# A change to a kernel

A Trainium2 kernel in raw Bass for eight cores. Each change is traced through the code before it is run; then its result is given, and at the end why.

## The inputs

From the reference program:

~~~python
D_MODEL = 2048
BATCH = 1
SEQ = 512
DEPTH = 1
D_MIX = D_MODEL
D_ATTN = D_MIX // 2
D_CONV = D_MIX - D_ATTN
ATTN_HEAD_DIM = 64
ATTN_VALUE_DIM = 2 * ATTN_HEAD_DIM
N_ATTN_HEADS = D_ATTN // ATTN_VALUE_DIM
QK_COLS = N_ATTN_HEADS * 2 * ATTN_HEAD_DIM
V_COLS = N_ATTN_HEADS * ATTN_VALUE_DIM
GLU_COLS = 2 * D_CONV
D_IN_PROJ = 2 * QK_COLS + V_COLS + GLU_COLS
CONV_WIDTH = 31
QUERY_BLOCK = 128
REL_BUCKETS = 32
REL_MAX_EXACT = REL_BUCKETS // 2
REL_MAX_DISTANCE = 128
PEER_HEADS = 8
PEER_N_KEYS = 128
PEER_N_EXPERTS = PEER_N_KEYS * PEER_N_KEYS
PEER_KEY_DIM = 256
PEER_HALF_DIM = PEER_KEY_DIM // 2
PEER_TOPK = 16
PEER_TOKEN_BLOCK = 128
LN_EPS = 1e-5
DEEPNORM_ALPHA = (2.0 * DEPTH) ** 0.25
DEEPNORM_BETA = (8.0 * DEPTH) ** -0.25
kernel_name = "hybrid_diffattn_conformer_peer_deepnorm"
_drawn_inputs = setup_inputs
def setup_inputs(seed: int = 0) -> dict:
    key = jax.random.key(seed)
    ks = jax.random.split(key, 24)
    f32 = jnp.float32
    nrm = lambda k, shape: jax.random.normal(k, shape, f32)
    L = DEPTH
    return {
        "x": nrm(ks[0], (BATCH, SEQ, D_MODEL)),
        "w_in": nrm(ks[1], (L, D_MODEL, D_IN_PROJ)) * D_MODEL ** -0.5,
        "b_glu": 0.02 * nrm(ks[2], (L, GLU_COLS)),
        "conv_w": nrm(ks[3], (L, CONV_WIDTH, D_CONV)) * CONV_WIDTH ** -0.5,
        "conv_b": 0.02 * nrm(ks[4], (L, D_CONV)),
        "conv_ln_g": 1.0 + 0.02 * nrm(ks[5], (L, D_CONV)),
        "conv_ln_b": 0.02 * nrm(ks[6], (L, D_CONV)),
        "lambda_q1": 0.1 * nrm(ks[7], (L, ATTN_HEAD_DIM)),
        "lambda_k1": 0.1 * nrm(ks[8], (L, ATTN_HEAD_DIM)),
        "lambda_q2": 0.1 * nrm(ks[9], (L, ATTN_HEAD_DIM)),
        "lambda_k2": 0.1 * nrm(ks[10], (L, ATTN_HEAD_DIM)),
        "subln_g": 1.0 + 0.02 * nrm(ks[11], (L, ATTN_VALUE_DIM)),
        "rel_bias": 0.1 * nrm(ks[12], (REL_BUCKETS, N_ATTN_HEADS)),
        "w_out": nrm(ks[13], (L, D_MIX, D_MODEL)) * (D_MIX ** -0.5) * DEEPNORM_BETA,
        "ln1_g": 1.0 + 0.02 * nrm(ks[14], (L, D_MODEL)),
        "ln1_b": 0.02 * nrm(ks[15], (L, D_MODEL)),
        "peer_wq": nrm(ks[16], (L, D_MODEL, PEER_HEADS * PEER_KEY_DIM)) * D_MODEL ** -0.5,
        "peer_keys": nrm(ks[17], (L, PEER_HEADS, 2, PEER_N_KEYS, PEER_HALF_DIM)) * PEER_HALF_DIM ** -0.5,
        "peer_u": nrm(ks[18], (L, PEER_N_EXPERTS, D_MODEL)) * D_MODEL ** -0.5,
        "peer_v": nrm(ks[19], (L, PEER_N_EXPERTS, D_MODEL)) * DEEPNORM_BETA,
        "ln2_g": 1.0 + 0.02 * nrm(ks[20], (L, D_MODEL)),
        "ln2_b": 0.02 * nrm(ks[21], (L, D_MODEL)),
    }
def setup_inputs(seed=0):
    import zlib
    import numpy as np
    out = dict(_drawn_inputs(seed))
    spreads = {}
    factors = {'b_glu': 2.91,
     'conv_ln_g': 2.832,
     'conv_ln_b': 3.117,
     'lambda_q2': 3.453,
     'lambda_k2': 5.172,
     'ln2_g': 8.247,
     'ln2_b': 7.945,
     'lambda_q1': 3.561,
     'lambda_k1': 4.627,
     'subln_g': 2.932}
    for name, (base, spread) in spreads.items():
        noise = np.random.default_rng([zlib.crc32(name.encode()), seed]).standard_normal(out[name].shape)
        drawn = base * np.exp(spread * noise) if base else spread * noise
        out[name] = __import__('jax').numpy.asarray(drawn.astype(out[name].dtype))
    for name, factor in factors.items():
        out[name] = (out[name] * factor).astype(out[name].dtype)
    return out
~~~

## The kernel

This version passes the check below. Parts that the changes do not touch are left out, as marked.

~~~python
import math
from contextlib import ExitStack
import numpy as np
import concourse.bass as bass
from concourse import mybir
from concourse.alu_op_type import AluOpType as ALU
F32 = mybir.dt.float32
F32R = mybir.dt.float32r
U32 = mybir.dt.uint32
ACT = mybir.ActivationFunctionType
AX_X = mybir.AxisListType.X
CORES = 8
P = 128
T = 512
OWN = T // CORES
D = 2048
KT = D // P
CB = 512
# ... lines 19 to 31 left out
TOPK = 16
# ... lines 33 to 37 left out
QK_COLS = HEADS * 2 * DH
V_COL0 = 2 * QK_COLS
GLU_COL0 = V_COL0 + HEADS * 2 * DH
BV = OWN - 1 + T
HALF = D // 2
LAST_CUTS = (0, CB, CB + CB // 2, HALF)
LK, UK = 4, 2
RAW_SLOTS = 6
HI_SLOTS = 6
KEY_SLOTS = 4
SLOT_BYTES = LK * 512 * 4
LATE_KEY_SLOTS = 2
ROOMS = RAW_SLOTS + KEY_SLOTS + 6 + LATE_KEY_SLOTS
BLOCK_UNITS = KT // UK
LOADS = ("KGGGGG" * 2 + "KGG" + "GQ" * 4 + "K" + "QQKQQKKK" + "O" * 5 + "XOXVVXVVXVVVVOO" + "A" * 8 + "W" * 16)
UNITS = len(LOADS) * LK // UK
def query_tile(r):
    return (0, 8, 4, 12)[r // 2] + r % 2 * UK
def value_part(n):
    return n // 2 % 2, n // 4 * 2 + n % 2
def at(kind, n):
    return 2 * [l for l, k in enumerate(LOADS) if k == kind][n // 2] + n % 2
def unit(u):
    return LOADS[u // 2], 2 * LOADS[:u // 2].count(LOADS[u // 2]) + u % 2
U_WQ = at("W", 0)
WIDE = [u for u in range(UNITS) if unit(u)[0] in "GKX"]
# ... lines 64 to 71 left out
CONV_BANK, LOGIT_BANK, TURN_BANK = 4, 6, 7
PX_BANKS = (0, 1)
PX_KEPT = 8
PV_BANK = 7
AT_BANK = 6
ACC = (5, 4, 3, 2)
X1_BANKS = (6, 7, 0, 1)
LN_BANK = 3
QP_BANKS = (0, 1)
# ... lines 81 to 89 stand in the diff
GATES_LATER = 3
FIRST_ROWS = 4
FIRST_LATE = U_WQ + 12
def bucket_ranges():
    out = [[] for _ in range(BUCKETS)]
    for n in range(T):
        b = n
        if n >= MAX_EXACT:
            b = MAX_EXACT + int(math.log(n / MAX_EXACT) / math.log(MAX_DISTANCE / MAX_EXACT) * (BUCKETS - MAX_EXACT))
            b = min(b, BUCKETS - 1)
        out[b].append(n)
    return [(o[0], o[-1]) if o else None for o in out]
def follow(kind, n):
# ... lines 103 to 109 stand in the diff
    slots = []
    for l in range(UNITS // 2):
        slots.append(min(range(ROOMS), key=lambda s: free[s]))
        free[slots[-1]] = 2 * l + 1
# ... lines 114 to 125 stand in the diff
    def __call__(self, ins):
        self.total += 1
        return ins.then_inc(self.sem, 1)
# ... lines 129 to 135 stand in the diff
    top = [BASE]
    def place(name, shape, dt, at=None):
        size = (int(np.prod(shape[1:])) * 4 + 31) // 32 * 32
        if at is None:
            at = top[0]
            top[0] += size
        assert at + size <= END, (name, at + size - END)
        return nc.alloc_sbuf_tensor_at(name, shape, dt, offset=at), at, at + size
    def fixed(name, shape, dt):
        return place(name, shape, dt)[0]
    actT, ACTT = place("actT", [P, KT, 2, T], F32R)[:2]
    RAW = place("rows", [P, RAW_SLOTS, LK, CB], F32)[1]
    hi, HI, HI_END = place("hi", [P, HI_SLOTS, UK, CB], F32R)
    kT, KT_AT, _ = place("kT", [P, HEADS, T], F32)
    pT_hi, PT, _ = place("pT_hi", [P, T // P, HEADS * OWN], F32R)
    pT_lo, _, PT_END = place("pT_lo", [P, T // P, HEADS * OWN], F32R)
    qs, MISC, _ = place("qs", [P, CB], F32)
    glu_raw = fixed("glu_raw", [CONV_T, 2, CB], F32)
# ... lines 154 to 156 left out
    x_tail, X_TAIL, MOMENTS_END = place("x_tail", [P, KT, TAIL], F32)
    MOMENTS = X_TAIL + KT * OWN * 4
    mixT = place("mixT", [P, KT, OWN], F32, X_TAIL)[0]
    ex, EX, EX_END = place("ex", [P, 2, T], F32)
    bias_t, BIAS, BIAS_END = place("bias_t", [P, 2, T], F32)
# ... lines 162 to 165 left out
    pars = fixed("pars", [P, CT * CH_PAR + HALO + 1 + T], F32)
# ... lines 167 to 169 left out
    pad_s = pars[:, CT * CH_PAR + HALO + 1:CT * CH_PAR + HALO + 1 + T]
# ... lines 171 to 176 left out
    conv_mu, e_ = place("conv_mu", [P, OWN], F32, MISC + CB * 4)[0::2]
# ... lines 178 to 187 left out
    x_rest, e_ = place("x_rest", [P, KT, REST], F32, KT_AT)[0::2]
    assert e_ <= PT_END
# ... lines 190 to 195 left out
    assert e_ <= EX_END
    PX = ACTT + (KEY_SLOTS + LATE_KEY_SLOTS) * SLOT_BYTES
    pxT = place("pxT", [P, PX_KEPT, HEADS * OWN], F32, PX)[0]
    homes = ([RAW + n * SLOT_BYTES for n in range(RAW_SLOTS)] + [ACTT + n * SLOT_BYTES for n in range(KEY_SLOTS)]
             + [MISC, KT_AT, KT_AT + SLOT_BYTES, QBLK, EX]
             + [ACTT + (KEY_SLOTS + n) * SLOT_BYTES for n in range(LATE_KEY_SLOTS)] + [PT + SLOT_BYTES])
    assert MISC + SLOT_BYTES <= PR_END and EX + SLOT_BYTES <= BIAS_END and QBLK + SLOT_BYTES <= CONV_END
    assert KT_AT + 2 * SLOT_BYTES <= PT
    raw = [place(f"raw{n}", [P, LK, CB], F32, home)[0] for n, home in enumerate(homes)]
    raw_low = [place(f"raw_low{n}", [P, LK, CB], F32R, home)[0] for n, home in enumerate(homes)]
    x1T = place("x1T", [P, KT, OWN], F32, HI)[0]
    x1 = place("x1", [P, D], F32, HI + 2 * UK * CB * 4)[0]
    gb2, e_ = place("gb2", [P, 2, HALF], F32, HI + 4 * UK * CB * 4)[0::2]
    assert e_ <= HI_END and wide_before(at("X", 2)) % HI_SLOTS == 2 and wide_before(at("X", 4)) % HI_SLOTS == 4
    keysT = place("keysT", [P, 2 * PH, NK], F32, PX + SLOT_BYTES)[0]
    gb1 = place("gb1", [P, 2, HALF], F32, PT)[0]
    junk = place("junk", [P, D], F32, PT)[0]
    assert PT + 2 * SLOT_BYTES == PT_END
# ... lines 214 to 221 left out
    assert e_ + 4 * 32 <= PX + SLOT_BYTES
    assert HI + KT * OWN * 4 == HI + UK * CB * 4
    sq_junk, e_ = place("sq_junk", [P, HEADS // 2, P], F32, HI + UK * CB * 4)[0::2]
    attn, e_ = place("attn", [P, DC // 2], F32, e_)[0::2]
    assert e_ <= HI + 2 * UK * CB * 4
    qs2 = place("qs2", [P, 2, CB], F32, HI + UK * CB * 4)[0]
# ... lines 228 to 235 left out
    pick_f, e_ = place("pick_f", [P, 2, TOPK], F32, e_)[0::2]
    ij, e_ = place("ij", [P, 2, TOPK], F32, e_)[0::2]
    name_f, e_ = place("name_f", [P, TOPK], F32, e_)[0::2]
    gate, e_ = place("gate", [P, SLOTS], F32, e_)[0::2]
    gsum, e_ = place("gsum", [P, 2], F32, e_)[0::2]
    idx, e_ = place("idx", [P, SLOTS], U32, e_)[0::2]
    dots, e_ = place("dots", [P, SLOTS], F32, e_)[0::2]
    gelu, e_ = place("gelu", [P, SLOTS], F32, e_)[0::2]
    assert e_ <= MOMENTS_END
# ... lines 245 to 250 stand in the diff
    with ctx:
# ... lines 252 to 260 stand in the diff
        unit_used = sem("unit_used")
        par_in = sem("par_in")
        consts = sem("consts")
        bv_built, bias_out = sem("bv_built"), sem("bias_out")
        bias_ok = sem("bias_ok")
        bias_in = [sem(f"bias_in{s}") for s in range(2)]
        lam_step, lam_exp = sem("lam_step"), sem("lam_exp")
        kT_ok, kT_late = sem("kT_ok"), sem("kT_late")
        glu_out, gate_sig = sem("glu_out"), sem("gate_sig")
        glu_step = sem("glu_step")
# ... lines 271 to 295 left out
        def wait_low(eng, u):
            eng.wait_ge(unit_lo, wide_before(u) + 1)
# ... lines 298 to 305 left out
        def unit_rows(u, slots):
            l, k0 = u * UK // LK, u * UK % LK
            return slots[slot_of[l]][:, k0:k0 + UK, :]
        def unit_raw(u):
            return unit_rows(u, raw)
        def unit_low(u):
            return unit_rows(u, raw_low)
        block = ctx.enter_context(nc.Block())
        @block.sync
        def _(sp):
            def source(l):
                if LOADS[l] == "X":
                    return x_loads[LOADS[:l].count("X")]
                return weights[l - LOADS[:l].count("X")]
            def load(l):
                s = slot_of[l]
                if load_before[l] is not None:
                    sp.wait_ge(unit_used, 2 * load_before[l] + 2)
                elif homes[s] == MISC:
# ... lines 325 to 349 stand in the diff
            store_half(sp, 0)
            sp.wait_ge(y_out, 6 * 16)
        @block.gpsimd
        def _(pool):
            nc.gpsimd.memset(ident[:, :], 0.0).then_inc(consts, 1)
            nc.gpsimd.memset(ones[:, :], 1.0).then_inc(consts, 1)
            nc.gpsimd.memset(pair_sum[:, :], 0.0).then_inc(consts, 1)
            nc.gpsimd.iota(iota_top[:, :], pattern=[[1, TOPK]], base=0, channel_multiplier=0,
                           allow_small_or_imprecise_dtypes=True).then_inc(consts, 1)
# ... lines 359 to 370 left out
            def last_columns():
                pool.wait_ge(gb2_in, 16)
                pool.wait_ge(y_z, 1)
                cols = slice(LAST_CUTS[2], HALF)
# ... lines 375 to 377 left out
            def gather(table, slots, arrived, j):
                s = j % len(slots)
                if j < len(slots):
                    pool.wait_ge(unit_used, 2 * max(l for l in range(UNITS // 2) if slot_of[l] == slots[s]) + 2)
                nc.gpsimd.indirect_dma_start(row_buffer(slots[s]), None, table[0],
                                             bass.IndirectOffsetOnAxis(idx[:, j:j + 1], 0)).then_inc(arrived[s], 16)
            def gather_u(j):
                if j % TOPK == 0 and j or j == 1:
                    pool.wait_ge(idx_ok, j // TOPK + 1)
                if j >= len(u_slots):
                    pool.wait_ge(dot_ok, j - len(u_slots) + 1)
                gather(peer_u, u_slots, u_in, j)
            def gather_v(j):
# ... lines 391 to 396 stand in the diff
            pool.wait_ge(idx_first, 1)
            gather_u(0)
            gather_v(0)
            for j in range(1, FIRST_ROWS):
                gather_u(j)
            u, v = FIRST_ROWS, 1
            while v < SLOTS:
                if u < SLOTS:
                    gather_u(u)
                    u += 1
                ready = u - 1 if u < SLOTS else SLOTS
                for _ in range(min(2, ready - v)):
                    gather_v(v)
                    v += 1
# ... lines 411 to 423 stand in the diff
                if n >= HI_SLOTS:
# ... lines 425 to 431 stand in the diff
                act.wait_ge(rest_in[i], 16)
                kts = slice(*PARTS[i])
                nc.scalar.activation(actT[:, kts, 0, 0:REST], x_rest[:, kts, :], ACT.Copy).then_inc(rest_hi, 1)
            def keep_keys(n, heads):
                act.wait_ge(unit_used, at("K", n) + 1)
                for h in heads:
                    nc.scalar.activation(kT[:, h, :], psum[:, K_BANKS[h % 4], :], ACT.Copy).then_inc(kT_ok, 1)
            def keep_glu(i, part):
                act.wait_ge(unit_used, at("G", (2 * i + part + 1) * BLOCK_UNITS - 1) + 1)
                if i:
                    act.wait_ge(glu_t, part + 1)
                nc.scalar.activation(glu_raw[:, part, :], psum[0:CONV_T, GLU_BANKS[2 * i + part], :], ACT.Copy).then_inc(glu_out, 1)
# ... lines 444 to 451 left out
            def keep_queries(b):
                act.wait_ge(unit_used, at("Q", b * BLOCK_UNITS + BLOCK_UNITS - 1) + 1)
                if b:
                    act.wait_ge(q_t, 1)
                nc.scalar.activation(qs[:, :], psum[:, Q_BANKS[b], :], ACT.Copy, scale=DH ** -0.5).then_inc(qs_ok, 1)
            def conv_mean():
                act.wait_ge(cl_sum, 1)
                nc.scalar.activation(conv_mu[:, :], psum[:, CONV_BANK, 0:OWN], ACT.Copy, scale=1.0 / DC).then_inc(cl_mu, 1)
# ... lines 460 to 470 left out
            def load_bias(h):
                for m in range(2):
                    act.dma_start(bias_t[m * OWN:(m + 1) * OWN, h % 2, :],
                                  bass.AP(bias_rows, h * BV, [[1, OWN], [1, T]])).then_inc(bias_in[h % 2], 16)
# ... lines 475 to 487 left out
            def keep_map(h):
                act.wait_ge(p_ps, h + 1)
                nc.scalar.activation(pT_hi[:, :, h * OWN:(h + 1) * OWN], psum[:, TURN_BANK, 0:4 * OWN].rearrange("p (k t) -> p k t", k=4),
                                     ACT.Copy).then_inc(p_hi, 1)
            def keep_px(n):
# ... lines 493 to 495 left out
                else:
                    act.wait_ge(unit_used, at("X", 2 * b + 1) + 1)
                if n >= PX_KEPT:
                    act.wait_ge(unit_used, at("V", 4 * (b - 2) + 3) + 1)
                nc.scalar.activation(pxT[:, n % PX_KEPT, :], psum[:, PX_BANKS[n % len(PX_BANKS)], :], ACT.Copy).then_inc(px_ok, 1)
            def head_squares():
                nc.scalar.activation(ms[:, 0:1], rsum[:, 0:1], ACT.Sqrt).then_inc(ms_ok, 1)
                act.wait_ge(ms_ok, 1)
                act.wait_ge(unit_used, at("V", KT - 1) + 1)
# ... lines 505 to 509 left out
            def keep_attn():
                act.wait_ge(attn_t, 1)
                nc.scalar.activation(mixT[:, 0:HEADS, :], psum[:, AT_BANK, :].rearrange("p (k t) -> p k t", k=HEADS),
                                     ACT.Copy, scale=sub_g).then_inc(mix_attn, 1)
            def load_residual():
                act.wait_ge(unit_used, at("X", 3) + 1)
                act.dma_start(x1[:, HALF:D], x_own).then_inc(own_in, 16)
            def load_last_norm():
                act.wait_ge(unit_used, at("X", 5) + 1)
                act.dma_start(gb2[:, :, :], gb_second).then_inc(gb2_in, 16)
            def load_first_norm():
                act.wait_ge(unit_used, at("X", 7) + 1)
                act.dma_start(gb1[:, :, :], gb_first).then_inc(gb1_in, 16)
            def load_sub_keys():
                act.wait_ge(unit_used, at("V", KT - 1) + 1)
# ... lines 525 to 528 left out
            def last_norm():
# ... lines 530 to 533 left out
                cols = slice(LAST_CUTS[2], HALF)
                nc.scalar.activation(y[:, cols], psum[:, ACC[1], LAST_CUTS[2] - CB:HALF - CB], ACT.Identity,
                                     scale=y_own[2][:, :], bias=y_own[3][:, :]).then_inc(y_z, 1)
            def keep_x1T(b):
                act.wait_ge(x1_t, b + 1)
                both = x1T[:, :, :].rearrange("p (h b k) t -> p b k h t", h=2, b=2)
                nc.scalar.activation(both[:, b, :, :, :], psum[:, X1_BANKS[b], :].rearrange("p (k h t) -> p k h t", k=4, h=2),
                                     ACT.Copy).then_inc(x1T_ok, 1)
            def x1_copy():
                act.wait_ge(ln_y, 2)
                act.wait_ge(x1_t, 2)
                nc.scalar.activation(x1[OWN:P, HALF:D], x1[OWN:P, 0:HALF], ACT.Copy).then_inc(x1_twin, 1)
                nc.scalar.activation(x1[0:OWN, HALF:D], x1[OWN:P, 0:HALF], ACT.Copy).then_inc(x1_twin, 1)
                act.wait_ge(x1_twin, 2)
                nc.scalar.activation(x1[OWN:P, 0:HALF], x1[0:OWN, 0:HALF], ACT.Copy).then_inc(x1_twin, 1)
            def keep_queries2(g):
                act.wait_ge(unit_used, U_WQ + (g + 1) * BLOCK_UNITS)
                nc.scalar.activation(qs2[:, g % 2, :], psum[:, ACC[g], :], ACT.Copy).then_inc(qs2_ok, 1)
# ... lines 552 to 555 left out
            def load_parameters():
                for dst, src in ((rel_t[:, :], rel_bias_t), (lam_in[:, :, :], lam_rows), (pars[:, :], par)):
                    act.dma_start(dst, src).then_inc(par_in, 16)
# ... lines 559 to 562 left out
            def then(kind, n, task, *args):
                after[at(kind, n)].append(lambda: task(*args))
            def when_used(kind, n, task, *args):
                after[follow(kind, n)].append(lambda: task(*args))
            then("G", 1, load_parameters)
            then("G", 10, store_bias)
            then("G", 11, lambda_exp)
            when_used("G", 7, keep_glu, 0, 0)
            when_used("K", 2, gate_sigmoid, 0)
            when_used("K", 3, first_biases)
            when_used("G", 15, keep_glu, 0, 1)
            then("G", 27, keep_glu, 1, 0)
# ... lines 575 to 617 left out
            for u in range(UNITS):
                window_parts(u, tail_high, rest_high)
                if u in WIDE:
                    high(u)
                for task in after.get(u, ()):
# ... lines 623 to 629 left out
                        gate_exp(g)
            nc.scalar.activation(ms[:, 1:2], ms[:, 0:1], ACT.Sqrt)
            last_norm()
            store_half(act, 1)
        @block.tensor
        def _(pe):
            def parts(u):
                return hi[:, wide_before(u) % HI_SLOTS, :, :], unit_low(u)
            def key_unit(u, r):
# ... lines 639 to 646 stand in the diff
                        for n, (wi, ai) in enumerate(PRODUCTS):
                            last = nc.tensor.matmul(psum[:, K_BANKS[c], :], w[wi][:, kk, c * P:(c + 1) * P], actT[:, kt, ai, :],
                                                    start=(kt == 0 and n == 0), stop=(kt == KT - 1 and n == 2))
                last.then_inc(unit_used, 1)
            def key_pair_unit(u, pair, r):
                w = [p.rearrange("p j (h c) -> p (j h) c", h=2) for p in parts(u)]
                for kk in range(2 * UK):
                    kt = r * 2 * UK + kk
                    for c in range(2):
                        if kt == 0:
                            pe.wait_ge(kT_ok, 2 * pair + c + 1)
                        for n, (wi, ai) in enumerate(PRODUCTS):
                            last = nc.tensor.matmul(psum[:, K_BANKS[2 * pair + c], :], w[wi][:, kk, c * P:(c + 1) * P], actT[:, kt, ai, :],
                                                    start=(kt == 0 and n == 0), stop=(kt == KT - 1 and n == 2))
                last.then_inc(unit_used, 1)
            def glu_unit(u, b, r):
# ... lines 663 to 670 stand in the diff
                        last = nc.tensor.matmul(psum[0:CONV_T, GLU_BANKS[b], :], actT[:, kt, ai, T - CONV_T:T], w[wi][:, kk, :],
                                                start=(kt == 0 and n == 0), stop=(kt == KT - 1 and n == 2))
                last.then_inc(unit_used, 1)
            def own_unit(u, kt0, bank, lhs, first, end):
                w = unit_raw(u)
                l = u * UK // LK
                pe.wait_ge(raw_in[slot_of[l]], 16 * slot_of[:l + 1].count(slot_of[l]))
                for kk in range(UK):
                    last = nc.tensor.matmul(psum[kk * OWN:(kk + 1) * OWN, bank, :], lhs(kt0 + kk), w[:, kk, :], start=first, stop=end)
# ... lines 680 to 687 stand in the diff
            def map_unit(u, b, r):
                if r % 2 == 0:
                    return
                if b == 0:
                    pe.wait_ge(p_lo, HEADS)
                for c in range(4):
                    n = 4 * b + c
                    bank = PX_BANKS[n % len(PX_BANKS)]
                    if n >= len(PX_BANKS):
                        pe.wait_ge(px_ok, n - len(PX_BANKS) + 1)
                    for kk in range(LK):
                        v = u - 1 + kk // UK
                        wide = (hi[:, wide_before(v) % HI_SLOTS, kk % UK, c * P:(c + 1) * P], unit_low(v)[:, kk % UK, c * P:(c + 1) * P])
                        for m, (wi, ai) in enumerate(PRODUCTS):
                            last = nc.tensor.matmul(psum[:, bank, :], wide[wi], (pT_hi, pT_lo)[ai][:, kk, :],
                                                    start=(kk == 0 and m == 0), stop=(kk == LK - 1 and m == 2))
                            if c == 3 and m == 2 and kk % UK == UK - 1:
# ... lines 705 to 707 left out
            def value_unit(u, b, r):
                w = unit_raw(u)
                l = u * UK // LK
# ... lines 711 to 715 left out
                pe.wait_ge(raw_in[slot_of[l]], 16 * slot_of[:l + 1].count(slot_of[l]))
                for kk in range(UK):
                    kt = r * UK + kk
                    if b == 0:
                        pe.wait_ge(px_ok, kt + 1)
                    for c in range(4):
                        h = 4 * b + c
                        last = nc.tensor.matmul(psum[c % 2 * OWN:(c % 2 + 1) * OWN, PV_BANK, h // 2 * P:(h // 2 + 1) * P],
                                                pxT[:, kt % PX_KEPT, h * OWN:(h + 1) * OWN], w[:, kk, c * P:(c + 1) * P],
                                                start=False, stop=(kt == KT - 1 and h >= HEADS - 2))
                last.then_inc(unit_used, 1)
            def rows_unit(u, part, b, r):
                w = unit_raw(u)
                l = u * UK // LK
# ... lines 730 to 734 left out
                pe.wait_ge(raw_in[slot_of[l]], 16 * slot_of[:l + 1].count(slot_of[l]))
# ... lines 736 to 739 left out
            def wq_unit(u, i, r):
                if i == 0:
                    pe.wait_ge(x1T_ok, r // 4 + 1)
                own_unit(u, query_tile(r), ACC[i], lambda kt: x1T[:, kt, :], r == 0, r == BLOCK_UNITS - 1)
# ... lines 744 to 771 left out
            def turn_maps(h):
# ... lines 773 to 777 left out
                for k in range(T // P):
# ... lines 779 to 817 left out
            def then(kind, n, task, *args):
                after[at(kind, n)].append(lambda: task(*args))
            then("K", 2, glu_transposes, 0, 0)
            then("G", 19, glu_transposes, 0, 1)
            then("G", 27, glu_transposes, 1, 0)
# ... lines 823 to 856 left out
            for u in range(UNITS):
                if u == 0:
                    pe.wait_ge(first_lo, 1)
                elif u in WIDE:
                    wait_low(pe, u)
                kind, n = unit(u)
                if kind == "G":
                    glu_unit(u, n // BLOCK_UNITS, n % BLOCK_UNITS)
                elif kind == "K" and n < BLOCK_UNITS:
                    key_unit(u, n)
                elif kind == "K":
                    key_pair_unit(u, (n - BLOCK_UNITS) // 4, n % 4)
                elif kind == "Q":
                    query_unit(u, n // BLOCK_UNITS, n % BLOCK_UNITS)
                elif kind == "X":
                    map_unit(u, n // 2, n)
                elif kind == "V":
                    value_unit(u, *value_part(n))
                elif kind == "W":
                    wq_unit(u, n // BLOCK_UNITS, n % BLOCK_UNITS)
                else:
                    rows_unit(u, "OA".index(kind), n // CT, n % CT)
# ... lines 879 to 881 left out
            def add_rows(j):
                pe.wait_ge(spread_ok, j + 1)
                pe.wait_ge(v_in[j % len(v_slots)], 16 * (j // len(v_slots) + 1))
                for b in range(2):
                    for h in range(2):
                        last = nc.tensor.matmul(psum[h * OWN:(h + 1) * OWN, ACC[b], :], spread[:, j % SPREADS, :],
                                                row_buffer(v_slots[j % len(v_slots)])[:, (2 * h + b) * CB:(2 * h + b + 1) * CB],
# ... lines 889 to 900 left out
            pe.wait_ge(x1_twin, 3)
            for b in range(2):
                for h in range(2):
                    nc.tensor.matmul(psum[h * OWN:(h + 1) * OWN, ACC[b], :], alpha_id[:, 0:OWN],
                                     x1[0:OWN, (2 * h + b) * CB:(2 * h + b + 1) * CB], start=True, stop=False)
            for j in range(SLOTS):
                add_rows(j)
                if j == SLOTS - 3:
                    keep_clock(10, QP_BANKS[0])
# ... lines 910 to 924 stand in the diff
            def tail_low(i):
                dve.wait_ge(tail_hi, i + 1)
                kts = slice(*PARTS[i])
                nc.vector.tensor_tensor(actT[:, kts, 1, REST:T], x_tail[:, kts, :], actT[:, kts, 0, REST:T].bitcast(F32),
                                        ALU.subtract).then_inc(tail_lo, 1)
            def rest_low(i):
                dve.wait_ge(rest_hi, i + 1)
                kts = slice(*PARTS[i])
                nc.vector.tensor_tensor(actT[:, kts, 1, 0:REST], x_rest[:, kts, :], actT[:, kts, 0, 0:REST].bitcast(F32),
                                        ALU.subtract).then_inc(rest_lo, 1)
            def bias_by_distance():
                dve.wait_ge(par_in, PARAMS)
                nc.vector.memset(bv[:, 0:OWN - 1], MASKED)
                nc.vector.tensor_copy(bv[:, OWN - 1:OWN - 1 + MAX_EXACT], rel_t[:, 0:MAX_EXACT])
                for b, span in enumerate(bucket_ranges()):
                    if b >= MAX_EXACT and span:
                        n = span[1] - span[0] + 1
                        last = nc.vector.tensor_copy(bv[:, OWN - 1 + span[0]:OWN - 1 + span[0] + n],
                                                     bass.AP(rel_t, b, [[BUCKETS, HEADS], [0, n]]))
# ... lines 944 to 949 left out
            def map_signs():
                dve.wait_ge(lam_exp, 1)
                nc.vector.tensor_tensor(neg_lam[:, :], lam_s[:, 1:2], lam_s[:, 0:1], ALU.subtract).then_inc(lam_step, 1)
# ... lines 953 to 958 left out
            def glu_value(i):
                half = slice(4 * i, 4 * i + 4)
# ... lines 961 to 969 left out
            def conv_taps(i, t0, t1):
                half = slice(4 * i, 4 * i + 4)
# ... lines 972 to 989 left out
            def query_blocks(b):
# ... lines 991 to 993 left out
                for m in range(2):
                    rows = slice(m * DH, (m + 1) * DH)
# ... lines 996 to 999 left out
            def sum_tiles(src):
                return nc.vector.reduce_sum(conv_s[:, 0 if src is conv_y else 1, :], src[:, :, :].rearrange("p c t -> p t c"), AX_X)
# ... lines 1002 to 1007 left out
            def conv_centre():
                dve.wait_ge(cl_mu, 1)
                nc.vector.tensor_tensor(conv_y[:, :, :], conv_y[:, :, :], over_channels(conv_mu), ALU.subtract).then_inc(cl_sub, 1)
# ... lines 1011 to 1015 left out
            def softmax_start(h):
# ... lines 1017 to 1020 left out
                row = bass.AP(bias_t, h % 2 * T + T - 1, [[2 * T, P], [-1, T]])
# ... lines 1022 to 1031 left out
            def map_low(h):
                dve.wait_ge(p_hi, h + 1)
                heads = slice(h * OWN, (h + 1) * OWN)
                nc.vector.tensor_tensor(pT_lo[:, :, heads], psum[:, TURN_BANK, 0:4 * OWN].rearrange("p (k t) -> p k t", k=4),
                                        pT_hi[:, :, heads].bitcast(F32), ALU.subtract).then_inc(p_lo, 1)
            def keep_late_keys():
                dve.wait_ge(unit_used, at("K", 15) + 1)
# ... lines 1039 to 1051 left out
            def add_mix(b):
                cols = x1[:, b * CB:(b + 1) * CB]
                dve.wait_ge(unit_used, at("A", CT * b + CT - 1) + 1)
                dve.wait_ge(own_in, 16)
                nc.vector.scalar_tensor_tensor(cols, x1[:, HALF + b * CB:HALF + (b + 1) * CB], ALPHA, psum[:, ACC[b], :],
# ... lines 1057 to 1059 left out
            def first_norm():
# ... lines 1061 to 1066 left out
                step(nc.vector.tensor_tensor(ln_dev[:, :], ln_mv[:, 0:1], mean, ALU.subtract))
# ... lines 1068 to 1073 left out
                for b in range(2):
                    cols = slice(b * CB, (b + 1) * CB)
                    step.wait(b)
                    step(nc.vector.scalar_tensor_tensor(x1[:, cols], x1[:, cols], ln_mean[:, :], gb1[:, 0, cols], ALU.subtract, ALU.mult))
# ... lines 1078 to 1107 left out
            def route_head(g):
# ... lines 1109 to 1113 left out
                first = bass.AP(top_v, 0, [[2 * TOPK, P], [1, TOPK], [0, TOPK]])
                second = bass.AP(top_v, TOPK, [[2 * TOPK, P], [0, TOPK], [1, TOPK]])
                route(nc.vector.tensor_tensor(cand[:, 0, :].rearrange("p (a b) -> p a b", a=TOPK), first, second, ALU.add))
# ... lines 1117 to 1140 left out
                s = slice(g * TOPK, (g + 1) * TOPK)
                known = 1 if g == 0 else 0
                nc.vector.tensor_copy(idx[:, g * TOPK + known:(g + 1) * TOPK], name_f[:, known:]).then_inc(idx_ok, 1)
                nc.vector.tensor_tensor(gate[:, s], best_v[:, 0, :], bass.AP(best_v, 0, [[TOPK, P], [0, TOPK]]),
                                        ALU.subtract).then_inc(diff_ok, 1)
# ... lines 1146 to 1153 left out
            def dot(j):
# ... lines 1155 to 1158 left out
                nc.vector.scalar_tensor_tensor(junk[:, :], row_buffer(u_slots[s]), 1.0, x1[:, :], ALU.mult, ALU.mult,
# ... lines 1160 to 1168 left out
            def then(kind, n, task, *args):
                after[at(kind, n)].append(lambda: task(*args))
            def when_used(kind, n, task, *args):
                after[follow(kind, n)].append(lambda: task(*args))
            then("G", 6, bias_by_distance)
            then("G", 7, lambda_sums)
            then("G", 13, map_signs)
            then("G", 23, glu_value, 0)
            then("G", 25, conv_taps, 0, 0, 4)
            then("G", 27, conv_taps, 0, 4, 8)
            then("G", 29, conv_taps, 0, 8, 12)
            then("G", 31, conv_taps, 0, 12, 14)
# ... lines 1181 to 1227 left out
            for u in range(FIRST_LATE):
                window_parts(u, tail_low, rest_low)
# ... lines 1230 to 1265 left out
            last(nc.vector.tensor_tensor(y_own[0][:, :], y_mv[:, 0:1], mean, ALU.subtract))
# ... lines 1267 to 1274 left out
            for n in range(2):
                cols = slice(LAST_CUTS[n], LAST_CUTS[n + 1])
                if n == 1:
                    dve.wait_ge(y_z, 1)
                last(nc.vector.scalar_tensor_tensor(y[:, cols], psum[:, ACC[n], 0:LAST_CUTS[n + 1] - LAST_CUTS[n]], y_mv[:, 0:1], gb2[:, 0, cols],
                                                    ALU.subtract, ALU.mult))
                last.wait()
                nc.vector.scalar_tensor_tensor(y[:, cols], y[:, cols], y_own[2][:, :], gb2[:, 1, cols], ALU.mult, ALU.add).then_inc(y_cols, 1)
def in_slot_order(rows):
    return rows.reshape(-1, P, rows.shape[1]).transpose(1, 0, 2).reshape(P, LK * CB)
def weight_loads(w_in, w_out, wq):
    loads = []
    for l, kind in enumerate(LOADS):
        n = 2 * LOADS[:l].count(kind)
        b, r = divmod(n, BLOCK_UNITS)
        w, col = w_in, 0
        if kind == "X":
            continue
        if kind == "G":
            b, col = (2, 0, 3, 1)[b], GLU_COL0
        elif kind == "K" and n < BLOCK_UNITS:
            col = QK_COLS
        elif kind == "K":
            row, col = n % 4 * LK * P, QK_COLS + CB + (n - BLOCK_UNITS) // 4 * CB // 2
            loads.append(in_slot_order(w[row:row + 2 * LK * P, col:col + CB // 2]))
            continue
        elif kind == "V":
            (b, r), col = value_part(n), V_COL0
        elif kind in "OA":
            b, r = divmod(n, CT)
            tiles = [w_out[(kt + (CT if kind == "O" else 0)) * P:][:P, h * HALF + b * CB:][:, :CB] for kt in (r, r + 1) for h in range(2)]
            loads.append(in_slot_order(np.concatenate(tiles)))
            continue
        row, col = r * UK * P, col + b * CB
        if kind == "W":
            w, row = wq, query_tile(r) * P
        loads.append(in_slot_order(w[row:row + LK * P, col:col + CB]))
    return np.stack(loads)
def kernel(x, w_in, b_glu, conv_w, conv_b, conv_ln_g, conv_ln_b, lambda_q1, lambda_k1, lambda_q2, lambda_k2, subln_g,
# ... lines 1314 to 1316 left out
    x = np.asarray(x)[0]
    def twice_by_halves(g, b):
        both = np.stack([np.asarray(g)[0], np.asarray(b)[0]]).reshape(2, 2, HALF)
        return np.repeat(both.transpose(1, 0, 2), OWN, axis=0)
    channels = np.concatenate([np.asarray(conv_w)[0], np.asarray(conv_b), np.asarray(conv_ln_g), np.asarray(conv_ln_b),
                               np.asarray(b_glu)[0].reshape(2, DC)]).reshape(CH_PAR, CT, P).transpose(2, 1, 0).reshape(P, CT * CH_PAR)
    by_pairs = np.asarray(peer_wq).reshape(D, 2, PH // 2, CB // 2).transpose(0, 2, 1, 3).reshape(D, D)
    shared = {
        "weights": weight_loads(np.asarray(w_in)[0], np.asarray(w_out)[0], by_pairs), "peer_u": peer_u, "peer_v": peer_v,
        "lam_rows": np.broadcast_to(np.concatenate([np.asarray(a) for a in (lambda_q1, lambda_k1, lambda_q2, lambda_k2)]), (P, 4, DH)),
        "gb_first": twice_by_halves(ln1_g, ln1_b), "gb_second": twice_by_halves(ln2_g, ln2_b),
        "rel_bias_t": np.asarray(rel_bias).T,
# ... lines 1329 to 1334 stand in the diff
        window = np.zeros((T, D), np.float32)
        window[first:] = x[:(c + 1) * OWN]
        turned = window.T.reshape(KT, P, T).transpose(1, 0, 2)
        pad_row = np.zeros(T, np.float32)
        pad_row[T - first:] = MASKED
        valid = np.zeros(T, np.float32)
        valid[first:] = 1.0
# ... lines 1342 to 1348 stand in the diff
    args = {n: nc.dram_tensor(n, a.shape, F32, kind="ExternalInput").ap() for n, a in in_maps[0].items()}
    out = nc.dram_tensor("out", (OWN, D), F32, kind="ExternalOutput").ap()
    layer(nc, out=out, **args)
    result = run_bass_kernel_spmd(nc, in_maps, core_ids=list(range(CORES)))
    return np.concatenate([result.results[c]["out"] for c in range(CORES)])[None]
~~~

## The check

Each version is built for the chip and then run in the instruction-level simulator with its race detector on. The run must end, and the outputs must be finite and agree with the reference within bounds. A version can fail by a data race, a semaphore race, a deadlock, NaN or inf, wrong values, a read of memory that it has not written, or a refusal by the build. The simulator fills memory that was never written with NaN and refuses most reads of bytes that still belong to an earlier tile. The race detector takes semaphore waits and drains, with what follows from them, as order. Queue order serves between TensorE's matmuls and transposes, except in the row-tile case below; on another engine it does not order a compute instruction's write after an earlier compute instruction's read, whatever the distance. It also counts as data races, when nothing orders them, two engines on one PSUM bank and 32-partition quadrant, reads included; two matmuls from different row tiles of one tiling mode into one bank and quadrant; and two Pool instructions in which different Q7 cores both read or both write the same 16 partitions, the cores being counted from each operand's start partition. A wait on an engine's compute instruction covers its earlier compute instructions. Most reads of SBUF or PSUM bytes last written under another tensor's name are refused, padding included.

## Change 1, to the kernel above

~~~diff
--- before.py
+++ after.py
@@ -81,9 +81,12 @@
 SC_BANKS = (6, 7)
 TAIL = 96
 REST = T - TAIL
-PARTS = ((0, 2), (2, 4), (4, 8), (8, 12), (12, 16))
+STAGED = 2 * UK
+PARTS = ((4, 16), (4, 8), (8, 12), (12, 16))
 LAST_REST = ("G", 20)
-PART_AT = {("K", 0): 0, ("K", 1): 1, ("G", 2): 2, ("G", 4): 3, ("G", 6): 4, ("K", 2): 2, ("K", 4): 3, ("K", 6): 4}
+TAIL_AT = ("G", 0)
+REST_AT = {("K", 2): 1, ("K", 4): 2, ("K", 6): 3}
+FIRST_SLOT, STAGE_SLOTS = 1, (0, 2)
 SLOTS = 4 * TOPK
 SPREADS = 8
 ROUTE_AFTER = {1: 8, 2: 14, 3: 22}
@@ -103,7 +106,7 @@
     v = at(kind, n)
     w = wide_before(v) + HI_SLOTS
     return WIDE[w] if w < len(WIDE) else max(v, WIDE[-1])
-FREE_AT = ([-1] * RAW_SLOTS + [at("K", 12 + n // 2) for n in range(KEY_SLOTS)]
+FREE_AT = ([-1, -3, -1] + [-2] * (RAW_SLOTS - 3) + [at("K", 12 + n // 2) for n in range(KEY_SLOTS)]
            + [at("O", 0)] + [at("O", 3)] * 3 + [at("O", 7)] + [at("K", 14)] * LATE_KEY_SLOTS + [at("X", 7)])
 def load_slots():
     free = list(FREE_AT)
@@ -114,12 +117,10 @@
     before = [max((k for k in range(l) if slots[k] == slots[l]), default=None) for l in range(len(slots))]
     return slots, before
 def window_parts(u, tail, rest):
-    kind, n = unit(u)
-    i = PART_AT.get((kind, n))
-    if i is not None and (kind == "G" or n < 2):
-        tail(i)
-    if i is not None and kind == "K":
-        rest(i)
+    if unit(u) == TAIL_AT:
+        tail(0)
+    if unit(u) in REST_AT:
+        rest(REST_AT[unit(u)])
 class Steps:
     def __init__(self, eng, sem):
         self.eng, self.sem, self.total = eng, sem, 0
@@ -129,7 +130,7 @@
     def wait(self, behind=0):
         if self.total > behind:
             self.eng.wait_ge(self.sem, self.total - behind)
-def layer(nc, x_tailT, x_restT, x_loads, x_own, par, lam_rows, weights, rel_bias_t,
+def layer(nc, first_rows, x_tailT, x_restT, x_loads, x_own, par, lam_rows, weights, rel_bias_t,
           gb_first, keys_t, peer_u, peer_v, gb_second, out):
     bias_rows = nc.dram_tensor("bias_rows", [HEADS, BV], F32, kind="Internal")
     BASE, END = 16512, 229344
@@ -245,6 +246,12 @@
     slot_of, load_before = load_slots()
     ring = sorted(range(ROOMS), key=lambda s: max(l for l in range(UNITS // 2) if slot_of[l] == s))
     u_slots, v_slots = ring[0:1] + ring[2:5], ring[1:2] + ring[5:]
+    assert slot_of[0] == FIRST_SLOT and tuple(slot_of[4:6]) == STAGE_SLOTS
+    stages = [place(f"stage{n}", [P, D], F32, RAW + FIRST_SLOT * SLOT_BYTES + (2 * n - 1) * UK * CB * 4)[0] for n in range(2)]
+    def stage_x(kt):
+        n = kt // UK
+        col = ((n + n + kt % UK) * CB) if n else kt * CB
+        return stages[n][:, col:col + CB]
     def row_buffer(s):
         return raw[s][:, :, :].rearrange("p j c -> p (j c)")
     ctx = ExitStack()
@@ -252,9 +259,11 @@
         psum = ctx.enter_context(nc.psum_tensor("psum", [P, 8, CB], F32))
         def sem(name):
             return ctx.enter_context(nc.semaphore(name))
-        tail_in, rest_in = ([sem(f"{n}_in{i}") for i in range(len(PARTS))] for n in ("tail", "rest"))
+        tail_in, rest_in = sem("tail_in"), [sem(f"rest_in{i}") for i in range(len(PARTS))]
+        stage_in = [sem(f"stage_in{n}") for n in range(2)]
+        stage_hi, stage_lo, stage_own = sem("stage_hi"), sem("stage_lo"), sem("stage_own")
         tail_hi, tail_lo, rest_hi, rest_lo = sem("tail_hi"), sem("tail_lo"), sem("rest_hi"), sem("rest_lo")
-        first_in, first_hi, first_lo = [sem(f"first_in{n}") for n in range(UK)], sem("first_hi"), sem("first_lo")
+        first_hi, first_lo = sem("first_hi"), sem("first_lo")
         raw_in = [sem(f"raw_in{s}") for s in range(ROOMS)]
         unit_hi = sem("unit_hi")
         unit_lo = sem("unit_lo")
@@ -325,25 +334,24 @@
                     sp.wait_ge(cl_mul, 1)
                 elif homes[s] == EX:
                     sp.wait_ge(p_ps, HEADS)
+                elif s in STAGE_SLOTS:
+                    sp.wait_ge(stage_lo, 2 + UK * STAGE_SLOTS.index(s))
+                    sp.wait_ge(stage_own, STAGE_SLOTS.index(s) + 1)
                 elif s >= RAW_SLOTS:
                     sp.wait_ge(unit_used, FREE_AT[s] + 1)
                 sp.dma_start(row_buffer(s), source(l)).then_inc(raw_in[s], 16)
-            def load_x(i, dst, src, arrived):
+            def load_tail(i):
                 k0, k1 = PARTS[i]
-                sp.dma_start(dst[:, k0:k1, :], src[:, k0:k1, :]).then_inc(arrived[i], 16)
+                sp.dma_start(x_tail[:, k0:k1, :], x_tailT[:, k0:k1, :]).then_inc(tail_in, 16)
             def load_rest(i):
-                if i < len(PARTS) - 1:
-                    load_x(i, x_rest, x_restT, rest_in)
+                k0, k1 = PARTS[i]
+                sp.dma_start(x_rest[:, k0:k1, :], x_restT[:, k0:k1, :]).then_inc(rest_in[i], 16)
             def load_window(u):
-                window_parts(u, lambda i: load_x(i, x_tail, x_tailT, tail_in), load_rest)
+                window_parts(u, load_tail, lambda i: None if i == len(PARTS) - 1 else load_rest(i))
                 if unit(u) == LAST_REST:
-                    load_x(len(PARTS) - 1, x_rest, x_restT, rest_in)
-            load_window(0)
-            for n in range(UK):
-                tile = slice(n * CB, (n + 1) * CB)
-                sp.dma_start(row_buffer(slot_of[0])[:, tile], source(0)[:, tile]).then_inc(first_in[n], 16)
-            load_window(1)
-            sp.dma_start(row_buffer(slot_of[0])[:, UK * CB:], source(0)[:, UK * CB:]).then_inc(raw_in[slot_of[0]], 16)
+                    load_rest(len(PARTS) - 1)
+            for n in range(2):
+                sp.dma_start(stages[n][:, :], first_rows[n]).then_inc(stage_in[n], 16)
             for l in range(1, UNITS // 2):
                 load_window(2 * l)
                 load(l)
@@ -391,6 +399,13 @@
                 if j >= len(v_slots):
                     pool.wait_ge(v_used, j - len(v_slots) + 1)
                 gather(peer_v, v_slots, v_in, j)
+            def stage_own_rows(n):
+                pool.wait_ge(stage_in[n], 16)
+                for kt in range(n * UK, (n + 1) * UK):
+                    last = nc.gpsimd.tensor_copy(x_tail[:, kt, TAIL - OWN:TAIL], stage_x(kt)[:, T - OWN:T])
+                last.then_inc(stage_own, 1)
+            stage_own_rows(0)
+            stage_own_rows(1)
             pool.wait_ge(par_in, PARAMS)
             for h in range(HEADS):
                 mask_bias(h)
@@ -411,13 +426,22 @@
             last_columns()
         @block.scalar
         def _(act):
+            def stage_high(kts):
+                for kt in kts:
+                    nc.scalar.activation(actT[:, kt, 0, :], stage_x(kt), ACT.Copy).then_inc(stage_hi, 1)
             def high(u):
                 l = u * UK // LK
                 if u == 0:
-                    act.wait_ge(first_in[0], 16)
+                    act.wait_ge(stage_in[0], 16)
+                    stage_high([0])
                     nc.scalar.activation(hi[:, 0, 0, :], unit_raw(0)[:, 0, :], ACT.Copy).then_inc(first_hi, 1)
-                    act.wait_ge(first_in[1], 16)
+                    stage_high([1])
                     nc.scalar.activation(hi[:, 0, 1, :], unit_raw(0)[:, 1, :], ACT.Copy).then_inc(unit_hi, 1)
+                    return
+                if u == 1:
+                    act.wait_ge(stage_in[1], 16)
+                    stage_high([2, 3])
+                    nc.scalar.activation(hi[:, 1, :, :], unit_raw(1), ACT.Copy).then_inc(unit_hi, 1)
                     return
                 act.wait_ge(raw_in[slot_of[l]], 16 * slot_of[:l + 1].count(slot_of[l]))
                 n = wide_before(u)
@@ -425,7 +449,7 @@
                     act.wait_ge(unit_used, WIDE[n - HI_SLOTS] + 1)
                 nc.scalar.activation(hi[:, n % HI_SLOTS, :, :], unit_raw(u), ACT.Copy).then_inc(unit_hi, 1)
             def tail_high(i):
-                act.wait_ge(tail_in[i], 16)
+                act.wait_ge(tail_in, 16)
                 kts = slice(*PARTS[i])
                 nc.scalar.activation(actT[:, kts, 0, REST:T], x_tail[:, kts, :], ACT.Copy).then_inc(tail_hi, 1)
             def rest_high(i):
@@ -639,8 +663,11 @@
                 w = parts(u)
                 for kk in range(UK):
                     kt = r * UK + kk
-                    if kk == 0 and ("K", r) in PART_AT:
-                        pe.wait_ge(rest_lo, PART_AT["K", r] + 1)
+                    if kt < STAGED:
+                        pe.wait_ge(stage_lo, kt + 1)
+                    elif kk == 0 and ("K", r) in REST_AT:
+                        pe.wait_ge(rest_lo, REST_AT["K", r])
+                        pe.wait_ge(tail_lo, 1)
                     if u == 0 and kk:
                         wait_low(pe, 0)
                     for c in range(4):
@@ -663,8 +690,8 @@
                 w = parts(u)
                 for kk in range(UK):
                     kt = r * UK + kk
-                    if kk == 0 and ("G", r) in PART_AT and b == 0:
-                        pe.wait_ge(tail_lo, PART_AT["G", r] + 1)
+                    if kt == STAGED:
+                        pe.wait_ge(tail_lo, 1)
                     if b >= 2 and kt == 0:
                         pe.wait_ge(glu_out, b - 1)
                     for n, (wi, ai) in enumerate(PRODUCTS):
@@ -680,8 +707,8 @@
                 last.then_inc(unit_used, 1)
             def query_unit(u, b, r):
                 if b == 0 and r == 0:
-                    for i in range(len(PARTS)):
-                        pe.wait_ge(tail_in[i], 16)
+                    pe.wait_ge(tail_in, 16)
+                    pe.wait_ge(stage_own, 2)
                 if r == 0:
                     pe.wait_ge(glu_out, 3 + b)
                 own_unit(u, r * UK, Q_BANKS[b], lambda kt: x_tail[:, kt, TAIL - OWN:TAIL], r == 0, r == BLOCK_UNITS - 1)
@@ -910,15 +937,23 @@
             join_halves()
         @block.vector
         def _(dve):
+            def stage_low(kts):
+                for kt in kts:
+                    dve.wait_ge(stage_hi, kt + 1)
+                    nc.vector.tensor_tensor(actT[:, kt, 1, :], stage_x(kt), actT[:, kt, 0, :].bitcast(F32), ALU.subtract).then_inc(stage_lo, 1)
             def low(u):
                 if u == 0:
+                    stage_low([0])
                     dve.wait_ge(first_hi, 1)
                     nc.vector.tensor_tensor(unit_low(0)[:, 0, :], unit_raw(0)[:, 0, :], hi[:, 0, 0, :].bitcast(F32),
                                             ALU.subtract).then_inc(first_lo, 1)
+                    stage_low([1])
                     dve.wait_ge(unit_hi, 1)
                     nc.vector.tensor_tensor(unit_low(0)[:, 1, :], unit_raw(0)[:, 1, :], hi[:, 0, 1, :].bitcast(F32),
                                             ALU.subtract).then_inc(unit_lo, 1)
                     return
+                if u == 1:
+                    stage_low([2, 3])
                 dve.wait_ge(unit_hi, wide_before(u) + 1)
                 nc.vector.tensor_tensor(unit_low(u), unit_raw(u), hi[:, wide_before(u) % HI_SLOTS, :, :].bitcast(F32),
                                         ALU.subtract).then_inc(unit_lo, 1)
@@ -1329,6 +1364,7 @@
         "keys_t": np.asarray(peer_keys)[0].reshape(2 * PH, NK, P).transpose(2, 0, 1),
     }
     shared = {n: np.ascontiguousarray(np.asarray(a)) for n, a in shared.items()}
+    k_first = shared["weights"][0]
     in_maps = []
     for c in range(CORES):
         first = T - (c + 1) * OWN
@@ -1342,7 +1378,9 @@
         halo_row = valid[T - CONV_T:T - OWN]
         par = np.concatenate([channels, np.broadcast_to(halo_row, (P, HALO)), np.asarray(subln_g)[0][:, None],
                               np.broadcast_to(pad_row, (P, T))], axis=1)
-        own = {"x_tailT": turned[:, :, REST:], "x_restT": turned[:, :, :REST], "x_loads": np.stack([in_slot_order(window[:, n * CB:(n + 1) * CB]) for n in range(D // CB)]),
+        first = [np.concatenate([turned[:, kt, :] for kt in range(2)] + [k_first[:, 0:UK * CB]], axis=1),
+                 np.concatenate([k_first[:, UK * CB:]] + [turned[:, kt, :] for kt in range(2, STAGED)], axis=1)]
+        own = {"first_rows": np.stack(first), "x_tailT": turned[:, :, REST:], "x_restT": turned[:, :, :REST], "x_loads": np.stack([in_slot_order(window[:, n * CB:(n + 1) * CB]) for n in range(D // CB)]),
                "x_own": x[c * OWN:(c + 1) * OWN].reshape(OWN, 2, HALF).transpose(1, 0, 2).reshape(P, HALF), "par": par}
         in_maps.append({**shared, **{n: np.ascontiguousarray(a) for n, a in own.items()}})
     nc = bacc.Bacc("TRN2", target_bir_lowering=False, num_devices=1)
~~~

### Trace

1. The hunks in order:
   - Constants: PARTS becomes ((4,16),(4,8),(8,12),(12,16)); adds STAGED=4, TAIL_AT, REST_AT, FIRST_SLOT=1 and STAGE_SLOTS=(0,2).
   - FREE_AT: reorders the six raw slots.
   - `window_parts`: tail(0) at G0, rest(1..3) at K2, K4, K6.
   - `layer`: a new input `first_rows`.
   - New SBUF names `stage0`, `stage1` over the raw rooms; the helper `stage_x`.
   - Semaphores: `tail_in` becomes single; `stage_in`, `stage_hi`, `stage_lo`, `stage_own` are added; `first_in` goes.
   - SP: load 0 is replaced by two stage DMAs; slots 0 and 2 get waits.
   - Pool: four-tile copy of own columns into `x_tail`.
   - ACT: `stage_high`, `high(0)`, `high(1)`, `tail_high`.
   - PE: waits in the key, GLU and query units.
   - DVE: `stage_low`, `low(0)`, `low(1)`.
   - Host: `first_rows` is built from `k_first` and `turned`.

2. Slots. FREE_AT starts (-1,-3,-1,-2,-2,-2), then large unit numbers. Load 0 takes slot 1 (free becomes 1). Loads 1, 2, 3 take slots 3, 4, 5 (free 3, 5, 7). Loads 4 and 5 take slots 0 and 2 (free 9, 11). Load 6 then takes slot 1, the minimum. The assertion `slot_of[0] == FIRST_SLOT and tuple(slot_of[4:6]) == STAGE_SLOTS` holds.

3. Geometry. SLOT_BYTES is 4*512*4 = 8192.
   - `stage0` starts at RAW+8192-4096 = RAW+4096 and ends at RAW+12288: the second half of slot 0, then the first half of slot 1.
   - `stage1` covers RAW+12288 to RAW+20480: the second half of slot 1, then the first half of slot 2.
   - On the host, `first_rows[0]` is turned tiles 0 and 1, then weight columns 0..1023; `first_rows[1]` is weight columns 1024..2047, then tiles 2 and 3.
   - `stage_x(0)` and `stage_x(1)` give columns 0 and 512 of stage0. `stage_x(2)` gives (1+1+0)*512 = 1024 and `stage_x(3)` gives 1536 of stage1.

   The data land where the helpers look. Reusing the host name `first` is harmless: it is set again at each trip, and the later printed lines do not need the old value.

4. Names on the first weights. Who writes the bytes that `high(0)` reads? The only writer is `sp.dma_start(stages[n][:, :], first_rows[n])`, under the names `stage0` and `stage1`. The loop `for l in range(1, UNITS // 2)` never calls `load(0)`, so nothing writes `raw1` before this point.

   The readers: `stage_high([0])` uses `stage_x`, the same name, and is in order. The next instruction is `nc.scalar.activation(hi[:, 0, 0, :], unit_raw(0)[:, 0, :], ACT.Copy)`, and `unit_raw(0)` is `raw[slot_of[0]]`, the tensor `raw1` at RAW+8192. Its row 0 is bytes RAW+8192 to RAW+10240, last written as `stage0`. The check refuses most reads of bytes last written under another tensor's name. The removed code wrote `row_buffer(slot_of[0])`, a view of `raw`, so writer and reader shared a name. `low(0)` and the `unit_raw(1)` reads repeat the mismatch. No wait can close this: the read is refused on every schedule.

5. Arrival counts for slot 1. The removed line `...then_inc(raw_in[slot_of[0]], 16)` was load 0's increment. The new DMAs increment only `stage_in[n]`. `high(12)`, the first unit of load 6, still waits for `16 * slot_of[:l + 1].count(slot_of[l])`. With l=6, slot 1 appears at loads 0 and 6, so the wait is for 32. `load(6)` itself waits `unit_used` >= 2 and brings `raw_in[1]` to 16. The next load of slot 1 needs load 6 to be used. So ACT stops at unit 12: a second fault, a hang, later than step 4.

6. Rest counts. `rest_high(i)` runs for i = 1, 2, 3 and increments `rest_hi` once each, for a total of 3. The unchanged `rest_low(i)` has `dve.wait_ge(rest_hi, i + 1)`, so it asks for 2, 3 and 4. At K2 (unit 12) DVE needs `rest_hi` >= 2, and the second increment comes only from ACT at K4 (unit 24). PE at unit 12 waits `rest_lo` >= 1, so `unit_used` stops and ACT cannot get more than six wide units ahead. This is also a hang, and the final wait for 4 could never be met.

7. Reuse of slots 0 and 2. `load(4)` waits `stage_lo` >= 2+2*0 = 2 and `stage_own` >= 1. `load(5)` waits for 4 and 2. Each `stage_lo` follows its `stage_hi`, so the ACT reads, DVE reads and Pool reads of those halves are finished. The Pool increment sits on the last of two copies, and a wait on an engine's compute instruction covers its earlier compute instructions. No race here.

8. Pool copies. `nc.gpsimd.tensor_copy` is fp32 SBUF to SBUF, legal on that engine; the Trainium skill's PSUM page only bars it from PSUM. It writes `x_tail` tiles 0..3, columns 32..95, while the tail DMA writes tiles 4..15, so the ranges are disjoint. The query unit reads columns 32..95 after `tail_in` >= 16 and `stage_own` >= 2. Tiles 0..3, columns 0..31 are unwritten, but the tail activation starts at tile 4.

9. TensorE operands. Tiles 0..3 of `actT` are written whole by `stage_high` and `stage_low`. `key_unit` waits `stage_lo` >= kt+1 for them, and the GLU units come after K0 and K1 in the queue. From tile 4 `glu_unit` waits `tail_lo` >= 1, which follows `tail_hi` >= 1 from the single tail(0). These orders hold.

10. `stage_lo` inside `low`. `low(0)` does tile 0, then waits `first_hi`, then does tile 1 and waits `unit_hi` >= 1. ACT issues in the same order: tile 0, weights 0, tile 1, weights 1. No cycle arises in the first two units.

11. Weighing. Three faults are certain: the refused read of `raw1` bytes written as `stage0` (step 4), the missing 16 on `raw_in[1]` (step 5), and the off-by-one on `rest_hi` (step 6). The first is met by ACT's second activation in unit 0; the other two only at unit 12. The forecast is a refused read of bytes belonging to another tensor, with a hang behind it should that read be let through.

Verdict before the run: it reads memory that it has not written, or goes out of bounds (chance of passing: 2 in 100).

### Result

The version read memory that it had not written, or went out of bounds.

~~~text
RuntimeError: Attempt to read data for sbuf tensor raw1_99 (id: 56) accessed memory that's potentially conflicting with
  - stage0_168 (line 144, 
~~~

## Trying a fix

Step 4 found the refusal: `raw1_99` is what `unit_raw(0)` reads, `stage0_168` wrote its bytes; the message is cut after `line 144`. Steps 5 and 6 name two hangs behind it. The repair must supply stage-named weight views, 16 on `raw_in[1]`, and `rest_hi` counts from 1.

~~~diff
--- before.py
+++ after.py
@@ -261,9 +261,9 @@
             return ctx.enter_context(nc.semaphore(name))
         tail_in, rest_in = sem("tail_in"), [sem(f"rest_in{i}") for i in range(len(PARTS))]
-        stage_in = [sem(f"stage_in{n}") for n in range(2)]
         stage_hi, stage_lo, stage_own = sem("stage_hi"), sem("stage_lo"), sem("stage_own")
         tail_hi, tail_lo, rest_hi, rest_lo = sem("tail_hi"), sem("tail_lo"), sem("rest_hi"), sem("rest_lo")
         first_hi, first_lo = sem("first_hi"), sem("first_lo")
         raw_in = [sem(f"raw_in{s}") for s in range(ROOMS)]
+        stage_in = [sem("stage_in"), raw_in[FIRST_SLOT]]
         unit_hi = sem("unit_hi")
         unit_lo = sem("unit_lo")
@@ -317,4 +317,6 @@
             return slots[slot_of[l]][:, k0:k0 + UK, :]
         def unit_raw(u):
+            if u < 2:
+                return stages[u][:, (1 - u) * UK * CB:(2 - u) * UK * CB].rearrange("p (j c) -> p j c", j=UK)
             return unit_rows(u, raw)
         def unit_low(u):
@@ -964,5 +966,5 @@
                                         ALU.subtract).then_inc(tail_lo, 1)
             def rest_low(i):
-                dve.wait_ge(rest_hi, i + 1)
+                dve.wait_ge(rest_hi, i)
                 kts = slice(*PARTS[i])
                 nc.vector.tensor_tensor(actT[:, kts, 1, 0:REST], x_rest[:, kts, :], actT[:, kts, 0, 0:REST].bitcast(F32),
~~~

Units 0 and 1 now read columns 1024..2047 of `stage0` and 0..1023 of `stage1`, the names that wrote them. The second stage DMA raises `raw_in[1]` to 16, so load 6 reaches the 32 that unit 12 awaits; its increment follows both the stage increment and Pool's wait. `rest_low` now asks for 1, 2 and 3. What remains is a left-out line that still counts the old parts, or another hidden fault; a pass is likely. Chance of passing: 86 in 100.

The patched version passed the check.

The run confirms that the patched version meets no refused read, race or hang and gives values within bounds; it was not run on a chip. The three repairs were run together, so none is proven alone. The patch cures the missing 16 and the `rest_hi` count; the name hunk reads the same bytes as before. It adds no wait and keeps the merged transfers. The second stage DMA now shares its semaphore with load 6.

## Why change 1 failed

The check's rule decides the case: most reads of SBUF or PSUM bytes last written under another tensor's name are refused, this one among them. Before the change, writer and reader of the first weights both went through `raw`. For this message the repair only satisfies the name rule; a chip reads addresses, and `stage_in` orders the read after the full 16. A chip would still be harmed by the version's other two faults, by the code's arithmetic: a wait must be met by counts that are still given.

The trace in hindsight. The forecast before the run was right, and step 4 decided it. The failing run stopped at the refused read, so the hangs of steps 5 and 6 were not run; recounted, both stand, and the patched version has neither. In step 6, that `window_parts` calls `rest_low` at those units rests on the printed call in the DVE loop; the rest of that loop's body is left out. The race conclusions of steps 7 to 9 were not settled by the failing run. The patched version keeps those lines and passed with the race detector on.

To carry over. When a load is merged into a wider transfer under a new tensor name, check that every reader of those bytes uses that name until they are written again, and that every count the remaining waits ask for is still given.
